# A change to a kernel

A Trainium2 kernel in Tile. Each change is traced through the code before it is run; then its result is given, and at the end why.

## The inputs

From the reference program:

~~~python
D_MODEL = 1024
BATCH = 1
SEQ = 1024
DEPTH = 1
CHUNK = 64
QBLOCK = 128
D_CONV = D_MODEL
CONV_WIDTH = 31
N_DIFF_HEADS = 8
DIFF_HEAD_DIM = 64
D_ATTN = N_DIFF_HEADS * 2 * DIFF_HEAD_DIM
ROPE_DIM = DIFF_HEAD_DIM // 4
ROPE_THETA = 500000.0
N_BRANCHES = 2
EPS = 1e-6
SPLITS = (2 * D_CONV, D_CONV, D_ATTN, D_ATTN, D_ATTN, D_ATTN, N_BRANCHES * D_MODEL)
D_IN = sum(SPLITS)
kernel_name = "hybrid_conformer_diffattn_gated_block"
_first_inputs = setup_inputs
_narrow_inputs = setup_inputs
_drawn_inputs = setup_inputs
def setup_inputs(seed: int = 0) -> dict:
    key = jax.random.key(seed)
    ks = jax.random.split(key, 20)
    f32 = jnp.float32
    nrm = lambda k, shape, s: jax.random.normal(k, shape, f32) * s
    x = jax.random.normal(ks[0], (BATCH, SEQ, D_MODEL), f32)
    positions = jnp.broadcast_to(jnp.arange(SEQ, dtype=jnp.int32)[None, :], (BATCH, SEQ))
    return {
        "x": x,
        "positions": positions,
        "g_pre": 1.0 + nrm(ks[1], (DEPTH, D_MODEL), 0.02),
        "w_in": nrm(ks[2], (DEPTH, D_MODEL, D_IN), D_MODEL ** -0.5),
        "conv_w": nrm(ks[3], (DEPTH, CONV_WIDTH, 1, D_CONV), CONV_WIDTH ** -0.5),
        "conv_b": nrm(ks[4], (DEPTH, D_CONV), 0.02),
        "ln_g": 1.0 + nrm(ks[5], (DEPTH, D_CONV), 0.02),
        "ln_b": nrm(ks[6], (DEPTH, D_CONV), 0.02),
        "w_conv_proj": nrm(ks[7], (DEPTH, D_CONV, D_MODEL), D_CONV ** -0.5),
        "lambda_q1": nrm(ks[8], (DEPTH, DIFF_HEAD_DIM), 0.1),
        "lambda_k1": nrm(ks[9], (DEPTH, DIFF_HEAD_DIM), 0.1),
        "lambda_q2": nrm(ks[10], (DEPTH, DIFF_HEAD_DIM), 0.1),
        "lambda_k2": nrm(ks[11], (DEPTH, DIFF_HEAD_DIM), 0.1),
        "g_subln": 1.0 + nrm(ks[12], (DEPTH, 2 * DIFF_HEAD_DIM), 0.02),
        "w_attn_proj": nrm(ks[13], (DEPTH, D_ATTN, D_MODEL), D_ATTN ** -0.5),
        "w_out": nrm(ks[14], (DEPTH, D_MODEL, D_MODEL), D_MODEL ** -0.5),
        "g_post": 1.0 + nrm(ks[15], (DEPTH, D_MODEL), 0.02),
    }
def setup_inputs(seed=0):
    import zlib
    import numpy as np
    out = dict(_first_inputs(seed))
    spreads = {}
    factors = {'conv_b': 3.013,
     'ln_g': 4.856,
     'ln_b': 5.613,
     'lambda_k1': 8.0,
     'lambda_q2': 8.0,
     'g_subln': 5.957,
     'g_post': 4.043}
    for name, (base, spread) in spreads.items():
        noise = np.random.default_rng([zlib.crc32(name.encode()), seed]).standard_normal(out[name].shape)
        drawn = base * np.exp(spread * noise) if base else spread * noise
        out[name] = __import__('jax').numpy.asarray(drawn.astype(out[name].dtype))
    for name, factor in factors.items():
        out[name] = (out[name] * factor).astype(out[name].dtype)
    return out
def setup_inputs(seed=0):
    out = dict(_narrow_inputs(seed))
    wider = {'ln_g': 4.75, 'ln_b': 4.12, 'g_subln': 4.81, 'g_post': 3.31}
    for name, times in wider.items():
        mean = out[name].mean()
        out[name] = (mean + times * (out[name] - mean)).astype(out[name].dtype)
    return out
def setup_inputs(seed=0):
    import zlib
    import numpy as np
    out = dict(_drawn_inputs(seed))
    spreads = {}
    factors = {}
    for name, (base, spread) in spreads.items():
        noise = np.random.default_rng([zlib.crc32(name.encode()), seed]).standard_normal(out[name].shape)
        drawn = base * np.exp(spread * noise) if base else spread * noise
        out[name] = __import__('jax').numpy.asarray(drawn.astype(out[name].dtype))
    for name, factor in factors.items():
        out[name] = (out[name] * factor).astype(out[name].dtype)
    return out
~~~

## The kernel

This version passes the check below. Parts that the changes do not touch are left out, as marked.

~~~python
import math
from contextlib import ExitStack
import numpy as np
import concourse.bass as bass
import concourse.tile as tile
from concourse import bass_utils, mybir
from concourse.masks import make_identity
from concourse._compat import with_exitstack
F32 = mybir.dt.float32
F32R = mybir.dt.float32r
I32 = mybir.dt.int32
AF = mybir.ActivationFunctionType
# ... lines 13 to 16 left out
P = 128
D = 1024
T = 1024
NT = T // P
H = 8
HD = 64
ROPE = 16
CHUNK = 64
TAPS = 31
PAD = TAPS - 1
EPS = 1e-6
# ... lines 28 to 30 left out
HALF = 512
OFF_A, OFF_B, OFF_GA, OFF_Q, OFF_K, OFF_V, OFF_GB, OFF_MA, OFF_MB = (
    0, 1024, 2048, 3072, 4096, 5120, 6144, 7168, 8192)
def weight_blocks():
    blocks = []
    for p in range(4):
        maps = [(2 * p + i // 2, i % 2) for i in range(4)]
        q0 = [OFF_Q + h * P + m * HD for h, m in maps]
        k0 = [OFF_K + h * P + m * HD for h, m in maps]
        rope = [b + half * 8 + j for half in range(2) for j in range(8) for b in q0 + k0]
        rest = [b + d for b in q0 + k0 for d in range(ROPE, HD)]
        blocks.append((("qk", p, 0), rope, range(8)))
        for n in range(3):
            blocks.append((("qk", p, n + 1), rest[n * P:(n + 1) * P], range(8)))
        cols = list(range(OFF_V + p * 256, OFF_V + (p + 1) * 256))
        blocks.append((("v", p, 0), cols, range(0, 4)))
        blocks.append((("v", p, 1), cols, range(4, 8)))
    for name, off in (("a", OFF_A), ("b", OFF_B), ("ga", OFF_GA), ("gb", OFF_GB),
                      ("ma", OFF_MA), ("mb", OFF_MB)):
        for i in range(8):
            blocks.append(((name, i), list(range(off + i * P, off + (i + 1) * P)), range(8)))
    return blocks
@with_exitstack
def block_kernel(ctx, tc, x, positions, vecs, conv_w, lambdas, g_subln, g_post,
                 w_in, w_cp, w_ap, w_out, out):
    nc = tc.nc
    sb = lambda name, bufs=1: ctx.enter_context(tc.tile_pool(name=name, bufs=bufs))
# ... lines 58 to 65 stand in the diff
        return tc.high_priority(offset=-n)
    def psum_g():
# ... lines 68 to 81 stand in the diff
    make_identity(nc, ident)
    ones_d = const.tile([P, P], F32, name="ones_d")
    nc.vector.memset(ones_d, 1.0 / D)
    ones_e = const.tile([P, P], F32, name="ones_e")
    nc.vector.memset(ones_e, 1.0 / P)
    vec = const.tile([P, 4, 8], F32, name="vec")
    cw = const.tile([P, 8, TAPS], F32, name="cw")
    gsub = const.tile([P, 1], F32, name="gsub")
    lamv = const.tile([P, 4, HD], F32, name="lamv")
    posi = apool.tile(blk, I32, name="posi", tag="wtH", bufs=2)
    nc.sync.dma_start(out=vec, in_=vecs)
    def load_small():
        nc.sync.dma_start(out=posi, in_=positions.broadcast_to([P, T]))
        nc.sync.dma_start(out=cw, in_=conv_w)
        nc.sync.dma_start(out=gsub, in_=g_subln)
        nc.sync.dma_start(out=lamv, in_=lambdas.broadcast_to([P, 4 * HD]).rearrange("p (a b) -> p a b", a=4))
    epst = const.tile([P, 1], F32, name="epst")
    nc.vector.memset(epst, EPS)
    def rsqrt_small(v, r):
        shp = [v.shape[0], v.shape[1]]
        q = tmp_pool.tile(shp, F32, name="rq", bufs=2)
        nc.vector.reciprocal(out=q, in_=v)
        y = tmp_pool.tile(shp, F32, name="ry", bufs=2)
        nc.scalar.activation(out=y, in_=q, func=AF.Sqrt)
        nc.vector.tensor_tensor(out=q, in0=y, in1=y, op=ALU.mult)
        nc.vector.tensor_tensor(out=q, in0=q, in1=v, op=ALU.mult)
        nc.vector.tensor_scalar(out=q, in0=q, scalar1=-0.5, scalar2=1.5, op0=ALU.mult, op1=ALU.add)
        nc.vector.tensor_tensor(out=r, in0=y, in1=q, op=ALU.mult)
    wsrc = {}
    for i, (key, _, _) in enumerate(weight_blocks()):
        wsrc[key] = w_in[i]
    for i in range(8):
# ... lines 114 to 123 stand in the diff
    order += [("ma", i) for i in range(8)]
    order += [("ga", i) for i in range(8)]
    order += [("cp", i) for i in range(8)]
# ... lines 127 to 143 stand in the diff
            load_weight()
        r = loaded.pop(key)
        while nextw[0] < len(order) and len(loaded) < AHEAD - 1:
            load_weight()
        return r
    def product(acc, lH, lL, rH, rL, n=8):
        for d in range(n):
            a, b, c, e = lH(d), lL(d), rH(d), rL(d)
            nc.tensor.matmul(acc, a, c, start=(d == 0), stop=False)
            nc.tensor.matmul(acc, a, e, start=False, stop=False)
            nc.tensor.matmul(acc, b, c, start=False, stop=(d == n - 1))
    def project(key, rhs, hh, acc=None):
        wH, wL = key
        if acc is None:
            acc = psum_g()
        sl = slice(hh * HALF, (hh + 1) * HALF)
        product(acc, lambda d: wH[:, d * P:(d + 1) * P], lambda d: wL[:, d * P:(d + 1) * P],
                lambda d: rhs[0][d][:, sl], lambda d: rhs[1][d][:, sl])
        return acc
    hH = [hpool.tile(blk, F32R, name="hH", tag="h") for _ in range(8)]
    hL = [hpool.tile(blk, F32R, name="hL", tag="h") for _ in range(8)]
    ss = const.tile([P, 8], F32, name="ss")
    rx = const.tile([P, 8], F32, name="rx")
    load_weight()
    for g in range(2):
        for t in range(4 * g, 4 * g + 4):
            junk = apool.tile(blk, F32, name="junk", tag="wtL", bufs=2)
            nc.scalar.activation(out=junk, in_=xt[t], func=AF.Square, accum_out=ss[:, t:t + 1])
        gs = slice(4 * g, 4 * g + 4)
        nc.vector.tensor_scalar(out=ss[:, gs], in0=ss[:, gs], scalar1=1.0 / D, scalar2=EPS,
                                op0=ALU.mult, op1=ALU.add)
        rsqrt_small(ss[:, gs], rx[:, gs])
        for t in range(4 * g, 4 * g + 4):
            nc.vector.tensor_scalar(out=xt[t], in0=xt[t], scalar1=rx[:, t:t + 1], scalar2=None, op0=ALU.mult)
        sl = slice(g * HALF, (g + 1) * HALF)
        for d in range(8):
            pt = psum_s()[:, 0, :]
            for j in range(4):
                nc.tensor.transpose(out=pt[:, j * P:(j + 1) * P], in_=xt[4 * g + j][:, d * P:(d + 1) * P],
                                    identity=ident)
            nc.scalar.activation(out=hH[d][:, sl], in_=pt, func=AF.Copy, scale=vec[:, 0, d:d + 1])
            nc.vector.scalar_tensor_tensor(out=hL[d][:, sl], in0=pt, scalar=vec[:, 0, d:d + 1],
                                           in1=hH[d].bitcast(F32)[:, sl], op0=ALU.mult, op1=ALU.subtract)
# ... lines 187 to 193 stand in the diff
    nc.vector.tensor_tensor(out=lam[:, 2:3], in0=lam[:, 1:2], in1=lam[:, 0:1], op=ALU.subtract)
    nc.vector.tensor_scalar(out=lam[:, 2:3], in0=lam[:, 2:3], scalar1=-LAMBDA_INIT, scalar2=None, op0=ALU.add)
# ... lines 196 to 202 stand in the diff
    col = const.tile([P, 4], F32, name="col")
# ... lines 204 to 210 stand in the diff
    nc.vector.tensor_tensor(out=patf2, in0=patf2, in1=ident, op=ALU.mult)
    nc.vector.tensor_reduce(out=col[:, 1:2], in_=patf2, op=ALU.add, axis=AX.X)
    nc.vector.memset(col[0:64, 2:3], HD ** -0.5)
    nc.vector.memset(col[64:128, 2:3], 1.0)
    nc.vector.memset(col[0:64, 3:4], 1.0)
# ... lines 216 to 223 stand in the diff
    PI = 3.1415925
    MAGIC = 12582912.0
    nc.vector.tensor_copy(out=ang, in_=posi)
    nc.vector.tensor_scalar(out=ang, in0=ang, scalar1=col[:, 0:1], scalar2=None, op0=ALU.mult)
    nc.vector.tensor_scalar(out=kk, in0=ang, scalar1=1.0 / (2 * math.pi), scalar2=MAGIC, op0=ALU.mult, op1=ALU.add)
    nc.vector.tensor_scalar(out=kk, in0=kk, scalar1=-MAGIC, scalar2=None, op0=ALU.add)
    for c in (C1, C2, C3):
        nc.vector.scalar_tensor_tensor(out=ang, in0=kk, scalar=-c, in1=ang, op0=ALU.mult, op1=ALU.add)
    nc.vector.tensor_scalar(out=ang, in0=ang, scalar1=PI, scalar2=-PI, op0=ALU.min, op1=ALU.max)
    nc.scalar.activation(out=kk, in_=ang, func=AF.Abs)
    nc.vector.tensor_scalar(out=kk, in0=kk, scalar1=-1.0, scalar2=math.pi / 2, op0=ALU.mult, op1=ALU.add)
    nc.scalar.activation(out=sin, in_=ang, func=AF.Sin, scale=col[:, 3:4])
    nc.scalar.activation(out=cos, in_=kk, func=AF.Sin)
    nc.vector.tensor_scalar(out=sin, in0=sin, scalar1=col[:, 1:2], scalar2=None, op0=ALU.mult)
    nc.vector.tensor_scalar(out=cos, in0=cos, scalar1=col[:, 1:2], scalar2=None, op0=ALU.mult)
    qk_rope = [dram.tile([P, T], F32, name=f"qk_rope{p}") for p in range(4)]
# ... lines 240 to 269 stand in the diff
        vL = [apool.tile([P, 4, 256], F32R, name="vL", tag="v", bufs=4) for _ in range(2)]
        ws = (w0, w1)
        for t2 in range(4):
            acc = psum_g().rearrange("p (a b) -> p a b", a=2)
            for u in range(2):
                sl = slice((2 * t2 + u) * P, (2 * t2 + u + 1) * P)
                product(acc[:, u, :],
                        lambda d: hH[d][:, sl], lambda d: hL[d][:, sl],
                        lambda d: ws[d // 4][0][:, (d % 4) * 256:(d % 4 + 1) * 256],
                        lambda d: ws[d // 4][1][:, (d % 4) * 256:(d % 4 + 1) * 256])
            g, o = t2 // 2, (t2 % 2) * 2
            nc.scalar.copy(out=vH[g][:, o:o + 2, :], in_=acc)
            nc.vector.tensor_tensor(out=vL[g][:, o:o + 2, :], in0=acc, in1=vH[g].bitcast(F32)[:, o:o + 2, :],
# ... lines 283 to 302 stand in the diff
        st = [stacks(p, 2 * hh + m) for m in range(2)]
        vH, vL = vt[p]
        vs = slice(hh * P, (hh + 1) * P)
        o = apool.tile(blk, F32, name="o", tag="o", bufs=1)
        for j in range(4):
            nb = 2 * j + 2
            wtH = [apool.tile([P, 4, 256], F32R, name="wtH", tag="wtH", bufs=2) for _ in range((nb + 3) // 4)]
            wtL = [apool.tile([P, 4, 256], F32R, name="wtL", tag="wtL", bufs=2) for _ in range((nb + 3) // 4)]
            for u in range(2):
                i = 2 * j + u
                n = (i + 1) * P
                qs = slice(i * P, (i + 1) * P)
                nm = tmp_pool.tile([P, 2], F32, name="nm")
                Z = tmp_pool.tile([P, 2], F32, name="Z")
                es = []
                if n <= HALF:
                    s = psum_s()
                    views = [s[:, m:m + 1, :n] for m in range(2)]
                else:
                    views = [psum_s()[:, :, :n // 2] for m in range(2)]
                for m in range(2):
                    k, qh, ql = st[m]
                    sv = views[m]
                    c, w = sv.shape[1], sv.shape[2]
                    for a in range(c):
                        ks = slice(a * w, (a + 1) * w)
                        nc.tensor.matmul(sv[:, a, :], qh[:, qs], k[:, ks], start=True, stop=False)
                        nc.tensor.matmul(sv[:, a, :], ql[:, qs], k[:, ks], start=False, stop=True)
# ... lines 331 to 337 stand in the diff
                rz = tmp_pool.tile([P, 2], F32, name="rz")
                nc.vector.reciprocal(out=rz, in_=Z)
                nc.vector.tensor_tensor(out=rz[:, 1:2], in0=rz[:, 1:2], in1=neglam, op=ALU.mult)
                nc.scalar.activation(out=es[1][:, :n], in_=es[1][:, :n], func=AF.Copy, scale=rz[:, 1:2])
                nc.vector.scalar_tensor_tensor(out=es[0][:, :n], in0=es[0][:, :n], scalar=rz[:, 0:1],
                                               in1=es[1][:, :n], op0=ALU.mult, op1=ALU.add)
                for g in range((i + 4) // 4):
                    nk = min(4, i + 1 - 4 * g)
                    pt = ps.tile([P, 4, P], F32, name="ps_t", tag="t", bufs=1)
                    for b in range(nk):
                        kb = 4 * g + b
                        nc.tensor.transpose(out=pt[:, b, :], in_=es[0][:, kb * P:(kb + 1) * P], identity=ident)
                    us = slice(u * P, (u + 1) * P)
                    nc.scalar.copy(out=wtH[g][:, :nk, us], in_=pt[:, :nk, :])
                    nc.vector.tensor_tensor(out=wtL[g][:, :nk, us], in0=pt[:, :nk, :],
                                            in1=wtH[g].bitcast(F32)[:, :nk, us], op=ALU.subtract)
            g, b = (nb - 1) // 4, (nb - 1) % 4
            nc.gpsimd.memset(wtH[g].bitcast(F32)[:, b, 0:P], 0.0)
            nc.gpsimd.memset(wtL[g].bitcast(F32)[:, b, 0:P], 0.0)
            av = ps.tile([P, 256], F32, name="ps_av", tag="av", bufs=1)
            product(av, lambda d: vH[d // 4][:, d % 4, vs], lambda d: vL[d // 4][:, d % 4, vs],
                    lambda d: wtH[d // 4][:, d % 4, :], lambda d: wtL[d // 4][:, d % 4, :], n=nb)
# ... lines 360 to 379 stand in the diff
    nc.vector.tensor_scalar(out=orow, in0=orow, scalar1=EPS, scalar2=None, op0=ALU.add)
# ... lines 381 to 431 stand in the diff
        nc.sync.dma_start(out=o, in_=o_dram[h])
        r = block("or")
        nc.sync.dma_start(out=r, in_=ors_dram[h:h + 1, :].broadcast_to([P, T]))
        nc.vector.scalar_tensor_tensor(out=o, in0=o, scalar=gsub, in1=r, op0=ALU.mult, op1=ALU.mult)
        w = weight(("gb", h))
        a, b = block("ogH", F32R), block("ogL", F32R)
        for hh in range(2):
            sl = slice(hh * HALF, (hh + 1) * HALF)
            acc = project(w, hT, hh)
            sg = halftile("sg")
            nc.scalar.activation(out=sg, in_=acc, func=AF.Silu)
            nc.vector.tensor_tensor(out=o[:, sl], in0=o[:, sl], in1=sg, op=ALU.mult)
        nc.scalar.copy(out=a, in_=o)
# ... lines 445 to 450 stand in the diff
        for hh in range(2):
            acc = project(w, hT, hh)
            th = halftile("th")
            nc.scalar.activation(out=th, in_=acc, func=AF.Tanh, scale=0.5)
            ths.append(th)
        w = weight(("ap", i))
        yb = block("yb")
        for hh in range(2):
            acc = project(w, (ogH, ogL), hh)
# ... lines 460 to 516 stand in the diff
            sg = halftile("sg")
            nc.scalar.activation(out=sg, in_=acc, func=AF.Silu)
            nc.vector.tensor_tensor(out=c[:, sl], in0=c[:, sl], in1=sg, op=ALU.mult)
        nc.scalar.copy(out=a, in_=c)
        nc.gpsimd.tensor_tensor(out=b, in0=c, in1=a.bitcast(F32), op=ALU.subtract)
        zH.append(a)
        zL.append(b)
    yH, yL = [], []
    for i in range(8):
        w = weight(("cp", i))
        yb = block("ybr")
# ... lines 528 to 534 stand in the diff
            nc.vector.scalar_tensor_tensor(out=t[:, sl], in0=t[:, sl], scalar=1.0, in1=acc, op0=ALU.add, op1=ALU.mult)
            nc.gpsimd.tensor_tensor(out=t[:, sl], in0=t[:, sl], in1=yb[:, sl], op=ALU.add)
            nc.scalar.copy(out=a[:, sl], in_=t[:, sl])
            nc.gpsimd.tensor_tensor(out=b[:, sl], in0=t[:, sl], in1=a.bitcast(F32)[:, sl], op=ALU.subtract)
        yH.append(a)
# ... lines 540 to 553 stand in the diff
        xr = upool.tile(blk, F32, name="xr", tag="u")
        nc.sync.dma_start(out=xr, in_=x[ts, :])
        acc = psum_s()
        s2 = tmp_pool.tile([P, 2], F32, name="s2")
        for n in range(2):
            nsl = slice(n * HALF, (n + 1) * HALF)
            product(acc[:, n, :], lambda d: yH[d][:, ts], lambda d: yL[d][:, ts],
                    lambda d: woH[d][:, nsl], lambda d: woL[d][:, nsl])
            junk = halftile("junk")
            nc.scalar.activation(out=junk, in_=acc[:, n, :], func=AF.Square, accum_out=s2[:, n:n + 1])
        v = tmp_pool.tile([P, 1], F32, name="v1")
        nc.vector.tensor_tensor(out=v, in0=s2[:, 0:1], in1=s2[:, 1:2], op=ALU.add)
        nc.vector.tensor_scalar(out=v, in0=v, scalar1=0.25 / D, scalar2=EPS, op0=ALU.mult, op1=ALU.add)
        r = tmp_pool.tile([P, 1], F32, name="r1")
        rsqrt_small(v, r)
        nc.vector.tensor_scalar(out=r, in0=r, scalar1=0.5, scalar2=None, op0=ALU.mult)
        for n in range(2):
            nsl = slice(n * HALF, (n + 1) * HALF)
            res = halftile("res")
            nc.vector.scalar_tensor_tensor(out=res, in0=acc[:, n, :], scalar=r, in1=gp[:, nsl],
                                           op0=ALU.mult, op1=ALU.mult)
            nc.vector.tensor_tensor(out=res, in0=res, in1=xr[:, nsl], op=ALU.add)
            nc.sync.dma_start(out=out[ts, nsl], in_=res)
def kernel(**inputs):
    import concourse.bacc as _bacc
# ... lines 579 to 582 left out
    w_in = np.stack([w[list(tiles)][:, :, cols].transpose(1, 0, 2).reshape(P, -1)
                     for _, cols, tiles in weight_blocks()])
    square = lambda m: cont(m.reshape(8, P, 8, P).transpose(2, 1, 0, 3).reshape(8, P, D))
    arrays = {
        "x": cont(a["x"][0]),
        "positions": cont(a["positions"]),
        "vecs": cont(np.stack([a[n][0].reshape(8, P).T for n in ("g_pre", "conv_b", "ln_g", "ln_b")], axis=1)),
        "conv_w": cont(a["conv_w"][0, :, 0].reshape(TAPS, 8, P).transpose(2, 1, 0)),
# ... lines 591 to 596 left out
        "w_out": cont(a["w_out"][0].reshape(8, P, D)),
    }
    nc = _bacc.Bacc("TRN2", target_bir_lowering=False, num_devices=1)
    args = [nc.dram_tensor(n, v.shape, mybir.dt.from_np(v.dtype), kind="ExternalInput").ap()
            for n, v in arrays.items()]
    args.append(nc.dram_tensor("out", (T, D), F32, kind="ExternalOutput").ap())
# ... lines 603 to 605 left out
    return r.results[0]["out"].reshape(1, T, D)
~~~

## The check

Each version is built for the chip and then run in the instruction-level simulator with its race detector on. The run must end, and the outputs must be finite and agree with the reference within bounds. A version can fail by a data race, a semaphore race, a deadlock, NaN or inf, wrong values, a read of memory that it has not written, or a refusal by the build. The simulator fills memory that was never written with NaN and refuses most reads of bytes that still belong to an earlier tile. Tile gives a tile its slot at its first write; tiles of one tag take their slots in the order in which the code first writes them, while other ready work may be reordered; a deadlock over slots is found when the kernel is built. The race detector takes semaphore waits and drains, with what follows from them, as order. Queue order serves between TensorE's matmuls and transposes, except in the row-tile case below; on another engine it does not order a compute instruction's write after an earlier compute instruction's read, whatever the distance. It also counts as data races, when nothing orders them, two engines on one PSUM bank and 32-partition quadrant, reads included; two matmuls from different row tiles of one tiling mode into one bank and quadrant; and two Pool instructions in which different Q7 cores both read or both write the same 16 partitions, the cores being counted from each operand's start partition. A wait on an engine's compute instruction covers its earlier compute instructions. Most reads of SBUF or PSUM bytes last written under another tensor's name are refused, padding included.

## Change 1, to the kernel above

~~~diff
--- before.py
+++ after.py
@@ -58,8 +58,10 @@
     const = sb("const")
     hpool = sb("hpool", 16)
     wpool = sb("wpool", 2)
-    half = sb("half", 4)
+    half = sb("half", 6)
     tmp_pool = sb("tiny", 4)
+    upool = sb("upool", 2)
+    cpool = sb("cpool", 1)
     dram = ctx.enter_context(tc.tile_pool(name="dram", bufs=1, space=DRAM))
     ps = ctx.enter_context(tc.tile_pool(name="ps", bufs=2, space=PSUM))
     def low(n):
@@ -68,14 +70,16 @@
         return ps.tile([P, HALF], F32, name="ps_g", tag="g", bufs=2)
     def psum_s():
         return ps.tile([P, 2, HALF], F32, name="ps_s", tag="s", bufs=2)
-    def halftile(name="hf"):
-        return half.tile([P, HALF], F32, name=name, tag="hf")
+    def halftile(name="hf", tag="hf", bufs=4):
+        return half.tile([P, HALF], F32, name=name, tag=tag, bufs=bufs)
+    def sidetile(name):
+        return halftile(name, "ha", 4)
     apool_cm = tc.tile_pool(name="attn", bufs=1)
     apool = apool_cm.__enter__()
     blk = [P, D]
     xt = []
     for t in range(NT):
-        xx = apool.tile(blk, F32, name="xt", tag="Q" if t < 6 else "e", bufs=6 if t < 6 else 3)
+        xx = apool.tile(blk, F32, name="xt", **(dict(tag="Q", bufs=4) if t < 4 else dict(tag="v", bufs=4)))
         nc.sync.dma_start(out=xx, in_=x[t * P:(t + 1) * P, :])
         xt.append(xx)
     ident = const.tile([P, P], F32, name="ident")
@@ -114,10 +118,14 @@
         wsrc[("ap", i)] = w_ap[i]
         wsrc[("cp", i)] = w_cp[i]
     order = []
+    order += [("qk", 0, n) for n in range(4)] + [("v", 0, 0), ("v", 0, 1)]
     for p in range(4):
-        order += [("qk", p, n) for n in range(4)] + [("v", p, 0), ("v", p, 1)]
-    for i in range(8):
-        order += [("b", i), ("a", i)]
+        order += [("b", 2 * p), ("a", 2 * p)]
+        if p < 3:
+            order += [("qk", p + 1, n) for n in range(4)]
+        order += [("b", 2 * p + 1), ("a", 2 * p + 1)]
+        if p < 3:
+            order += [("v", p + 1, 0), ("v", p + 1, 1)]
     order += [("gb", i) for i in range(8)]
     for i in range(8):
         order += [("mb", i), ("ap", i)]
@@ -127,17 +135,19 @@
     loaded = {}
     nextw = [0]
     AHEAD = 2
+    def split(src, wH, wL, eng=None):
+        raw = wpool.tile(blk, F32, name="wraw", tag="wr")
+        nc.sync.dma_start(out=raw, in_=src)
+        nc.scalar.copy(out=wH, in_=raw)
+        (eng or nc.gpsimd).tensor_tensor(out=wL, in0=raw, in1=wH.bitcast(F32), op=ALU.subtract)
     def load_weight():
         if nextw[0] >= len(order):
             return
         key = order[nextw[0]]
         nextw[0] += 1
-        raw = wpool.tile(blk, F32, name="wraw", tag="wr")
-        nc.sync.dma_start(out=raw, in_=wsrc[key])
+        wL = wpool.tile(blk, F32R, name="wL", tag="wL")
         wH = wpool.tile(blk, F32R, name="wH", tag="wH")
-        nc.scalar.copy(out=wH, in_=raw)
-        wL = wpool.tile(blk, F32R, name="wL", tag="wL")
-        nc.gpsimd.tensor_tensor(out=wL, in0=raw, in1=wH.bitcast(F32), op=ALU.subtract)
+        split(wsrc[key], wH, wL)
         loaded[key] = (wH, wL)
     def weight(key):
         while key not in loaded:
@@ -187,7 +197,7 @@
     hT = (hH, hL)
     load_small()
     lam = const.tile([P, 4], F32, name="lam")
-    ltmp = apool.tile([P, 2, HD], F32, name="ltmp", tag="st", bufs=2)
+    ltmp = half.tile([P, 2, HD], F32, name="ltmp", tag="hf", bufs=4)
     nc.vector.tensor_tensor(out=ltmp, in0=lamv[:, 0::2, :], in1=lamv[:, 1::2, :], op=ALU.mult)
     nc.vector.tensor_reduce(out=lam[:, 0:2], in_=ltmp, op=ALU.add, axis=AX.X)
     nc.scalar.activation(out=lam[:, 0:2], in_=lam[:, 0:2], func=AF.Exp)
@@ -196,7 +206,7 @@
     neglam = lam[:, 2:3]
     nc.vector.tensor_scalar(out=gsub, in0=gsub, scalar1=1.0 - LAMBDA_INIT, scalar2=None, op0=ALU.mult)
     nc.vector.tensor_scalar(out=cw, in0=cw, scalar1=0.5, scalar2=None, op0=ALU.mult)
-    pat = apool.tile([P, 2, 8, 8], F32, name="pat", tag="st", bufs=2)
+    pat = half.tile([P, 2, 8, 8], F32, name="pat", tag="hf", bufs=4)
     for j in range(8):
         f = float(np.float32(THETA) ** np.float32(-(2.0 * j) / ROPE))
         nc.gpsimd.memset(pat[:, :, j, :], f)
@@ -204,7 +214,7 @@
     patf = pat.rearrange("p a b c -> p (a b c)")
     nc.vector.tensor_tensor(out=patf, in0=patf, in1=ident, op=ALU.mult)
     nc.vector.tensor_reduce(out=col[:, 0:1], in_=patf, op=ALU.add, axis=AX.X)
-    pat2 = apool.tile([P, 16, 8], F32, name="pat2", tag="st", bufs=2)
+    pat2 = half.tile([P, 16, 8], F32, name="pat2", tag="hf", bufs=4)
     nc.gpsimd.memset(pat2[:, :, 0:4], HD ** -0.5)
     nc.gpsimd.memset(pat2[:, :, 4:8], 1.0)
     patf2 = pat2.rearrange("p a b -> p (a b)")
@@ -216,8 +226,8 @@
     nc.vector.memset(col[64:128, 3:4], -1.0)
     cos = apool.tile(blk, F32, name="cos", tag="cos")
     sin = apool.tile(blk, F32, name="sin", tag="sin")
-    ang = apool.tile(blk, F32, name="ang", tag="K", bufs=3)
-    kk = apool.tile(blk, F32, name="kk", tag="K", bufs=3)
+    ang = apool.tile(blk, F32, name="ang", tag="K", bufs=2)
+    kk = apool.tile(blk, F32, name="kk", tag="K", bufs=2)
     C1 = 6.28125
     C2 = float(np.float32(2 * math.pi - C1))
     C3 = float(np.float32(2 * math.pi - C1 - C2))
@@ -240,30 +250,34 @@
     qk_rest = [dram.tile([3 * P, T], F32, name=f"qk_rest{p}") for p in range(4)]
     o_dram = [dram.tile([P, T], F32, name=f"o_dram{h}") for h in range(H)]
     yb_dram = [dram.tile([P, T], F32, name=f"yb_dram{i}") for i in range(8)]
+    u_dram = [dram.tile([P, T], F32, name=f"u_dram{i}") for i in range(8)]
+    ta_dram = [dram.tile([P, T], F32, name=f"ta_dram{i}") for i in range(8)]
+    mu_dram = dram.tile([1, T], F32, name="mu_dram")
     cv_dram = [dram.tile([P, T], F32, name=f"cv_dram{i}") for i in range(8)]
     oss_dram = dram.tile([H, T], F32, name="oss_dram")
     ors_dram = dram.tile([H, T], F32, name="ors_dram")
     var_dram = dram.tile([1, T], F32, name="var_dram")
     rs_dram = dram.tile([1, T], F32, name="rs_dram")
     vt = {}
-    def qkv(p):
+    def qk(p):
         for n in range(4):
             w = weight(("qk", p, n))
-            st = apool.tile(blk, F32, name="qkst", tag="st", bufs=2)
+            dst = qk_rope[p] if n == 0 else qk_rest[p][(n - 1) * P:n * P]
             for hh in range(2):
                 sl = slice(hh * HALF, (hh + 1) * HALF)
                 acc = project(w, hT, hh)
+                st = halftile("qkst")
                 if n == 0:
                     t = halftile("ropet")
                     nc.vector.tensor_tensor(out=t[64:128], in0=acc[0:64], in1=sin[0:64, sl], op=ALU.mult)
                     nc.vector.tensor_tensor(out=t[0:64], in0=acc[64:128], in1=sin[64:128, sl], op=ALU.mult)
-                    nc.vector.tensor_tensor(out=st[:, sl], in0=acc, in1=cos[:, sl], op=ALU.mult)
-                    nc.gpsimd.tensor_tensor(out=st[:, sl], in0=st[:, sl], in1=t, op=ALU.add)
+                    nc.vector.tensor_tensor(out=st, in0=acc, in1=cos[:, sl], op=ALU.mult)
+                    nc.gpsimd.tensor_tensor(out=st, in0=st, in1=t, op=ALU.add)
                 else:
-                    s = (HD ** -0.5, col[:, 2:3], 1.0)[n - 1]
-                    nc.scalar.activation(out=st[:, sl], in_=acc, func=AF.Copy, scale=s)
-            dst = qk_rope[p] if n == 0 else qk_rest[p][(n - 1) * P:n * P]
-            nc.sync.dma_start(out=dst, in_=st)
+                    sc = (HD ** -0.5, col[:, 2:3], 1.0)[n - 1]
+                    nc.scalar.activation(out=st, in_=acc, func=AF.Copy, scale=sc)
+                nc.sync.dma_start(out=dst[:, sl], in_=st)
+    def values(p):
         w0 = weight(("v", p, 0))
         w1 = weight(("v", p, 1))
         vH = [apool.tile([P, 4, 256], F32R, name="vH", tag="v", bufs=4) for _ in range(2)]
@@ -283,20 +297,24 @@
                                     op=ALU.subtract)
         vt[p] = (vH, vL)
     def stacks(p, i):
-        kr = apool.tile(blk, F32, name="kraw", tag="kraw", bufs=1)
-        ql = apool.tile(blk, F32R, name="ql", tag="Q", bufs=6)
-        for dup in range(2):
-            for dst, m, base in ((kr, 4 + i, 192), (ql.bitcast(F32), i, 0)):
-                r0 = dup * 64
-                nc.sync.dma_start(out=dst[r0:r0 + ROPE], in_=qk_rope[p][m::8, :])
-                nc.sync.dma_start(out=dst[r0 + ROPE:r0 + 64],
-                                  in_=qk_rest[p][base + 48 * i:base + 48 * (i + 1), :])
-        k = apool.tile(blk, F32R, name="kst", tag="K", bufs=3)
-        nc.scalar.copy(out=k, in_=kr)
-        nc.gpsimd.tensor_tensor(out=k[64:128], in0=kr[64:128], in1=k.bitcast(F32)[64:128], op=ALU.subtract)
-        qh = apool.tile(blk, F32R, name="qh", tag="Q", bufs=6)
-        nc.scalar.copy(out=qh, in_=ql.bitcast(F32))
-        nc.gpsimd.tensor_tensor(out=ql, in0=ql.bitcast(F32), in1=qh.bitcast(F32), op=ALU.subtract)
+        k = apool.tile(blk, F32R, name="kst", tag="K", bufs=2)
+        qh = apool.tile(blk, F32R, name="qh", tag="Q", bufs=4)
+        ql = apool.tile(blk, F32R, name="ql", tag="Q", bufs=4)
+        for c in range(2):
+            sl = slice(c * HALF, (c + 1) * HALF)
+            raws = []
+            for m, base in ((4 + i, 192), (i, 0)):
+                raw = sidetile("qkraw")
+                for r0 in (0, 64):
+                    nc.sync.dma_start(out=raw[r0:r0 + ROPE], in_=qk_rope[p][m::8, sl])
+                    nc.sync.dma_start(out=raw[r0 + ROPE:r0 + 64],
+                                      in_=qk_rest[p][base + 48 * i:base + 48 * (i + 1), sl])
+                raws.append(raw)
+            nc.scalar.copy(out=k[:, sl], in_=raws[0])
+            nc.gpsimd.tensor_tensor(out=k[64:128, sl], in0=raws[0][64:128], in1=k.bitcast(F32)[64:128, sl],
+                                    op=ALU.subtract)
+            nc.scalar.copy(out=qh[:, sl], in_=raws[1])
+            nc.gpsimd.tensor_tensor(out=ql[:, sl], in0=raws[1], in1=qh.bitcast(F32)[:, sl], op=ALU.subtract)
         return k, qh, ql
     def head(p, hh):
         h = 2 * p + hh
@@ -331,7 +349,7 @@
                     nc.vector.memset(sv[0:64, c - 1, w - 64:w], NEG)
                     nc.vector.tensor_reduce(out=nm[:, m:m + 1], in_=sv, op=ALU.max,
                                             axis=AX.XY, negate=True)
-                    e = apool.tile(blk, F32, name="e", tag="e", bufs=3)
+                    e = apool.tile(blk, F32, name="e", tag="e", bufs=4)
                     nc.scalar.activation(out=e[:, :n].rearrange("p (a b) -> p a b", a=c), in_=sv, func=AF.Exp,
                                          bias=nm[:, m:m + 1], accum_out=Z[:, m:m + 1])
                     es.append(e)
@@ -360,20 +378,52 @@
             nc.scalar.copy(out=o[:, j * 256:(j + 1) * 256], in_=av)
         nc.sync.dma_start(out=o_dram[h], in_=o)
         for c in range(2):
-            row = halftile("row")
+            row = sidetile("row")
             sl = slice(c * HALF, (c + 1) * HALF)
-            sq = halftile("osq")
+            sq = sidetile("osq")
             nc.gpsimd.tensor_tensor(out=sq, in0=o[:, sl], in1=o[:, sl], op=ALU.mult)
             pr = ps.tile([P, HALF], F32, name="ps_r", tag="t", bufs=1)
             nc.tensor.matmul(pr, ones_e, sq, start=True, stop=True)
             nc.scalar.copy(out=row[0:1, :], in_=pr[0:1, :])
             nc.sync.dma_start(out=oss_dram[h:h + 1, sl], in_=row[0:1, :])
-    qkv(0)
+    LOW = 20000
+    def glu(i):
+        w = weight(("b", i))
+        ths = []
+        for hh in range(2):
+            acc = project(w, hT, hh)
+            th = halftile("th")
+            nc.scalar.activation(out=th, in_=acc, func=AF.Tanh, scale=0.5)
+            ths.append(th)
+        w = weight(("a", i))
+        for hh in range(2):
+            acc = project(w, hT, hh)
+            nc.vector.scalar_tensor_tensor(out=ths[hh], in0=ths[hh], scalar=1.0, in1=acc, op0=ALU.add, op1=ALU.mult)
+            nc.sync.dma_start(out=u_dram[i][:, hh * HALF:(hh + 1) * HALF], in_=ths[hh])
+        with low(LOW):
+            conv(i)
+    def conv(i):
+        u = upool.tile([P, PAD + T], F32, name="u", tag="u")
+        nc.gpsimd.memset(u[:, 0:PAD], 0.0)
+        nc.sync.dma_start(out=u[:, PAD:], in_=u_dram[i])
+        a = cpool.tile(blk, F32, name="cv", tag="c")
+        nc.vector.tensor_scalar(out=a, in0=u[:, 0:T], scalar1=cw[:, i, 0:1], scalar2=vec[:, 1, i:i + 1],
+                                op0=ALU.mult, op1=ALU.add)
+        for k in range(1, TAPS):
+            nc.vector.scalar_tensor_tensor(out=a, in0=u[:, k:k + T], scalar=cw[:, i, k:k + 1], in1=a,
+                                           op0=ALU.mult, op1=ALU.add)
+        nc.sync.dma_start(out=cv_dram[i], in_=a)
+    qk(0)
+    values(0)
     for p in range(4):
         head(p, 0)
         head(p, 1)
+        glu(2 * p)
         if p < 3:
-            qkv(p + 1)
+            qk(p + 1)
+        glu(2 * p + 1)
+        if p < 3:
+            values(p + 1)
     orow = tmp_pool.tile([P, HD], F32, name="orow", bufs=1)
     orr = tmp_pool.tile([P, HD], F32, name="orr", bufs=1)
     nc.sync.dma_start(out=orow, in_=oss_dram.rearrange("h (a b) -> (h a) b", b=HD))
@@ -381,51 +431,9 @@
     rsqrt_small(orow, orr)
     nc.sync.dma_start(out=ors_dram.rearrange("h (a b) -> (h a) b", b=HD), in_=orr)
     apool_cm.__exit__(None, None, None)
-    upool = sb("upool", 3)
-    bpool = sb("bpool", 22)
+    bpool = sb("bpool", 21)
     def block(name, dt=F32):
         return bpool.tile(blk, dt, name=name, tag="b")
-    us = []
-    total = None
-    CONV_LOW = 3000
-    state = {}
-    def glu(i):
-        wb = weight(("b", i))
-        u = upool.tile([P, PAD + T], F32, name="u", tag="u")
-        nc.gpsimd.memset(u[:, 0:PAD], 0.0)
-        ths = []
-        for hh in range(2):
-            acc = project(wb, hT, hh)
-            th = halftile("th")
-            nc.scalar.activation(out=th, in_=acc, func=AF.Tanh, scale=0.5)
-            ths.append(th)
-        wa = weight(("a", i))
-        for hh in range(2):
-            acc = project(wa, hT, hh)
-            nc.vector.scalar_tensor_tensor(out=u[:, PAD + hh * HALF:PAD + (hh + 1) * HALF], in0=ths[hh], scalar=1.0,
-                                           in1=acc, op0=ALU.add, op1=ALU.mult)
-        return u
-    tot = block("tot")
-    def conv(ids, uu):
-        accs = [block("cv") for _ in ids]
-        for k in range(TAPS):
-            for i, u, a in zip(ids, uu, accs):
-                if k == 0:
-                    nc.vector.tensor_scalar(out=a, in0=u[:, 0:T], scalar1=cw[:, i, 0:1], scalar2=vec[:, 1, i:i + 1],
-                                            op0=ALU.mult, op1=ALU.add)
-                else:
-                    nc.vector.scalar_tensor_tensor(out=a, in0=u[:, k:k + T], scalar=cw[:, i, k:k + 1], in1=a,
-                                                   op0=ALU.mult, op1=ALU.add)
-        for i, a in zip(ids, accs):
-            if i == 0:
-                nc.gpsimd.tensor_copy(out=tot, in_=a)
-            else:
-                nc.gpsimd.tensor_tensor(out=tot, in0=tot, in1=a, op=ALU.add)
-            nc.sync.dma_start(out=cv_dram[i], in_=a)
-    for i in range(8):
-        u = glu(i)
-        with low(CONV_LOW):
-            conv([i], [u])
     ogH, ogL = [], []
     for h in range(8):
         o = block("o")
@@ -445,6 +453,45 @@
         nc.gpsimd.tensor_tensor(out=b, in0=o, in1=a.bitcast(F32), op=ALU.subtract)
         ogH.append(a)
         ogL.append(b)
+    if True:
+        tot = block("tot")
+        nc.sync.dma_start(out=tot, in_=cv_dram[0])
+        for i in range(1, 8):
+            c = (cpool, upool)[i % 2].tile(blk, F32, name="cvs", tag="cu"[i % 2])
+            nc.sync.dma_start(out=c, in_=cv_dram[i])
+            nc.vector.tensor_tensor(out=tot, in0=tot, in1=c, op=ALU.add)
+        for hh in range(2):
+            sl = slice(hh * HALF, (hh + 1) * HALF)
+            pm = psum_s()[:, 0, :]
+            nc.tensor.matmul(pm, ones_d, tot[:, sl], start=True, stop=True)
+            row = sidetile("row")
+            nc.scalar.copy(out=row[0:1, :], in_=pm[0:1, :])
+            nc.sync.dma_start(out=mu_dram[:, sl], in_=row[0:1, :])
+        mu = upool.tile(blk, F32, name="mu", tag="u")
+        nc.sync.dma_start(out=mu, in_=mu_dram.broadcast_to([P, T]))
+        for i in range(8):
+            c = cpool.tile(blk, F32, name="cvr", tag="c")
+            nc.sync.dma_start(out=c, in_=cv_dram[i])
+            nc.vector.tensor_tensor(out=c, in0=c, in1=mu, op=ALU.subtract)
+            if i == 0:
+                nc.scalar.activation(out=tot, in_=c, func=AF.Square)
+            else:
+                sq = upool.tile(blk, F32, name="sq", tag="u")
+                nc.scalar.activation(out=sq, in_=c, func=AF.Square)
+                nc.vector.tensor_tensor(out=tot, in0=tot, in1=sq, op=ALU.add)
+        for hh in range(2):
+            row = sidetile("row")
+            sl = slice(hh * HALF, (hh + 1) * HALF)
+            pm = psum_s()[:, 0, :]
+            nc.tensor.matmul(pm, ones_d, tot[:, sl], start=True, stop=True)
+            nc.scalar.copy(out=row[0:1, :], in_=pm[0:1, :])
+            nc.sync.dma_start(out=var_dram[:, sl], in_=row[0:1, :])
+        vcol = tmp_pool.tile([P, 8], F32, name="vcol", bufs=1)
+        vr = tmp_pool.tile([P, 8], F32, name="vr", bufs=1)
+        nc.sync.dma_start(out=vcol, in_=var_dram.rearrange("o (a b) -> (o a) b", b=8))
+        nc.vector.tensor_scalar(out=vcol, in0=vcol, scalar1=EPS, scalar2=None, op0=ALU.add)
+        rsqrt_small(vcol, vr)
+        nc.sync.dma_start(out=rs_dram.rearrange("o (a b) -> (o a) b", b=8), in_=vr)
     for i in range(8):
         w = weight(("mb", i))
         ths = []
@@ -460,57 +507,27 @@
             nc.vector.scalar_tensor_tensor(out=yb[:, hh * HALF:(hh + 1) * HALF], in0=ths[hh], scalar=1.0,
                                            in1=acc, op0=ALU.add, op1=ALU.mult)
         nc.sync.dma_start(out=yb_dram[i], in_=yb)
-    ta = []
     for i in range(8):
         w = weight(("ma", i))
-        t = block("ta")
         for hh in range(2):
             acc = project(w, hT, hh)
-            nc.scalar.activation(out=t[:, hh * HALF:(hh + 1) * HALF], in_=acc, func=AF.Tanh, scale=0.5)
-        ta.append(t)
-    mu = block("mu")
-    for hh in range(2):
-        sl = slice(hh * HALF, (hh + 1) * HALF)
-        pm = psum_s()[:, 0, :]
-        nc.tensor.matmul(pm, ones_d, tot[:, sl], start=True, stop=True)
-        nc.scalar.copy(out=mu[:, sl], in_=pm)
-    cvs = []
-    vsum = tot
-    for i in range(8):
-        c = block("cvr") if i < 7 else upool.tile(blk, F32, name="cvr", tag="u")
-        nc.sync.dma_start(out=c, in_=cv_dram[i])
-        nc.vector.tensor_tensor(out=c, in0=c, in1=mu, op=ALU.subtract)
-        if i == 0:
-            vsum = block("vsum")
-            nc.scalar.activation(out=vsum, in_=c, func=AF.Square)
-        else:
-            sq = block("sq")
-            nc.scalar.activation(out=sq, in_=c, func=AF.Square)
-            nc.gpsimd.tensor_tensor(out=vsum, in0=vsum, in1=sq, op=ALU.add)
-        cvs.append(c)
-    for hh in range(2):
-        row = halftile("row")
-        sl = slice(hh * HALF, (hh + 1) * HALF)
-        pm = psum_s()[:, 0, :]
-        nc.tensor.matmul(pm, ones_d, vsum[:, sl], start=True, stop=True)
-        nc.scalar.copy(out=row[0:1, :], in_=pm[0:1, :])
-        nc.sync.dma_start(out=var_dram[:, sl], in_=row[0:1, :])
-    vcol = tmp_pool.tile([P, 8], F32, name="vcol", bufs=1)
-    vr = tmp_pool.tile([P, 8], F32, name="vr", bufs=1)
-    nc.sync.dma_start(out=vcol, in_=var_dram.rearrange("o (a b) -> (o a) b", b=8))
-    nc.vector.tensor_scalar(out=vcol, in0=vcol, scalar1=EPS, scalar2=None, op0=ALU.add)
-    rsqrt_small(vcol, vr)
-    nc.sync.dma_start(out=rs_dram.rearrange("o (a b) -> (o a) b", b=8), in_=vr)
+            th = halftile("th")
+            nc.scalar.activation(out=th, in_=acc, func=AF.Tanh, scale=0.5)
+            nc.sync.dma_start(out=ta_dram[i][:, hh * HALF:(hh + 1) * HALF], in_=th)
+    mu = upool.tile(blk, F32, name="mu2", tag="u")
+    nc.sync.dma_start(out=mu, in_=mu_dram.broadcast_to([P, T]))
     rs = upool.tile(blk, F32, name="rs", tag="u")
     nc.sync.dma_start(out=rs, in_=rs_dram.broadcast_to([P, T]))
     zH, zL = [], []
     for i in range(8):
-        c = cvs[i]
-        nc.gpsimd.tensor_tensor(out=c, in0=c, in1=rs, op=ALU.mult)
+        c = cpool.tile(blk, F32, name="cvr", tag="c")
+        nc.sync.dma_start(out=c, in_=cv_dram[i])
+        nc.vector.tensor_tensor(out=c, in0=c, in1=mu, op=ALU.subtract)
+        nc.vector.tensor_tensor(out=c, in0=c, in1=rs, op=ALU.mult)
         nc.scalar.activation(out=c, in_=c, func=AF.Silu, scale=vec[:, 2, i:i + 1], bias=vec[:, 3, i:i + 1])
         w = weight(("ga", i))
         a = block("zH", F32R)
-        b = block("zL", F32R) if i < 6 else upool.tile(blk, F32R, name="zL", tag="u")
+        b = block("zL", F32R)
         for hh in range(2):
             sl = slice(hh * HALF, (hh + 1) * HALF)
             acc = project(w, hT, hh)
@@ -528,7 +545,8 @@
         nc.sync.dma_start(out=yb, in_=yb_dram[i])
         a = hpool.tile(blk, F32R, name="yH", tag="h")
         b = hpool.tile(blk, F32R, name="yL", tag="h")
-        t = ta[i]
+        t = block("tar")
+        nc.sync.dma_start(out=t, in_=ta_dram[i])
         for hh in range(2):
             sl = slice(hh * HALF, (hh + 1) * HALF)
             acc = project(w, (zH, zL), hh)
@@ -540,14 +558,11 @@
         yL.append(b)
     woH, woL = [], []
     for d in range(8):
-        raw = wpool.tile(blk, F32, name="wraw", tag="wr")
-        nc.sync.dma_start(out=raw, in_=w_out[d])
         a, b = block("woH", F32R), block("woL", F32R)
-        nc.scalar.copy(out=a, in_=raw)
-        nc.gpsimd.tensor_tensor(out=b, in0=raw, in1=a.bitcast(F32), op=ALU.subtract)
+        split(w_out[d], a, b, (nc.vector, nc.gpsimd)[d % 2])
         woH.append(a)
         woL.append(b)
-    gp = upool.tile(blk, F32, name="gp", tag="u")
+    gp = cpool.tile(blk, F32, name="gp", tag="c")
     nc.sync.dma_start(out=gp, in_=g_post.broadcast_to([P, D]))
     for t in range(NT):
         ts = slice(t * P, (t + 1) * P)
~~~

### Trace

1. Hunks in diff order.
   - Pools: `half` default 6, new `upool` (2) and `cpool` (1) opened before `apool`.
   - `halftile` takes tag and bufs; `sidetile` uses tag "ha", 4.
   - `xt` goes to tags "Q" (4) and "v" (4).
   - `order` is interleaved; `split` is factored out of `load_weight`.
   - `ltmp`, `pat`, `pat2` move to "hf"; `ang`, `kk` to "K" with 2.
   - New `u_dram`, `ta_dram`, `mu_dram`; `qkv` splits into `qk` and `values`.
   - `stacks` works by halves through "ha"; "e" has 4; head rows use "ha".
   - `glu` and `conv` run inside the head loop, conv at low priority.
   - `bpool` is 21; the norm goes through DRAM and is recomputed; `ta` goes through DRAM.
   - `w_out` uses `split`; `gp` is in `cpool`.

2. Space, in bytes per partition.
   - const: 3·512 + 128 + 992 + 1024, plus six small tiles at 32, is 3872.
   - hpool 65536; wpool 3·2·4096 = 24576; half (4+4)·2048 = 16384.
   - tiny: rq and ry 1024, nm/Z/rz 384, orow/orr 512, vcol/vr 64, s2/v1/r1 384, total 2368.
   - upool 2·4224 = 8448; cpool 4096.
   - apool slots: Q 4, v 4, e 4, wtH 2, wtL 2, K 2, cos, sin, o, that is 21·4096 = 86016.
   - Sum 211296. The Trainium skill's SBUF page gives about 208 KiB usable. It fits with about 1,500 spare.
   - bpool is also 21·4096 and replaces apool, so the tail has the same peak. The old peak by the same count was 211040.

3. Pool nesting: `upool` and `cpool` are opened before `apool_cm`, and `bpool` after `apool_cm.__exit__`. Conv tiles that outlive the attention section therefore do not sit in the freed area. Closed.

4. Does `order` match consumption? The code consumes qk0 ×4, v0 ×2; then for each p: b2p, a2p, qk(p+1), b2p+1, a2p+1, v(p+1). The list is built in that order. For p=3 both `if p < 3` drop out, leaving b6, a6, b7, a7. Then gb, mb/ap, ma, ga and cp follow as the tail calls them. A mismatch would make `weight` load extra keys and exhaust two slots; there is none.

5. Weight slots: `w0 = weight(v0)` prefetches v1, and `w1 = weight(v1)` prefetches the next key, a third tile in a tag of two. Can this lock? The third wH is first written after w0's release, and w0's readers are the v matmuls. These need w0, w1, hT, psum_g and v slots, none of which depends on the third load; other ready work may pass it. In `glu`, b is fully projected before `weight(("a", i))` prefetches into its slot. `wL` being requested before `wH` is harmless, since they are different tags and a slot is taken at first write.

6. Tags in apool.
   - Q: xt 0..3, then per head qh, ql, qh, ql, which is exactly 4; the next head waits for the previous score matmuls only.
   - K: ang and kk die at the `cos` and `sin` activations, then two kst per head.
   - v: xt 4..7 die at the transposes, then vH ×2 and vL ×2. `values(p + 1)` is called after `head(p, 1)`, so vt[p]'s readers precede it.
   - e: two per row, 4 slots. No cycle in any of them.

7. `stacks`: for p=0, i=0, `qk_rope[p][4::8, sl]` is 16 rows into raw[0:16] and raw[64:80], and 48 rows at base 192 go into raw[16:64] and raw[80:128]. All 128 rows by 512 columns are written before `nc.scalar.copy(out=k[:, sl]...)`. The last i=3 uses rows 7, 15, ... and 192+144..383, inside 384. k, qh and ql get both halves. The ql matmul sees q minus its high part, as before.

8. Pool core question: `raws[0][64:128]` is read from start partition 64, and the slot may next become `osq`, written by Pool from partition 0. The Trainium skill's GPSIMD page says consecutive Pool instructions do not order different cores and asks for a semaphore wait. Is there one? A new tile in the slot depends on the old tile's release, which depends on all its accessors, and Tile emits the wait across that. The k subtract reads and writes k at 64 with both inputs at 64, and only ScalarE writes k elsewhere. For the reused slot and for k, closed.

9. "ha" demand: two raws per half, or a row and an osq; 4 slots suffice. "hf" demand: st plus ropet, or two ths plus a following project; `weight` takes no hf tile. Four suffice.

10. `qk` writes `st` per half and stores `dst[:, sl]`, so both halves of each DRAM tile are written before `stacks` reads them. The rope products take one PSUM and one SBUF input on VectorE, which is legal, and the Pool add has SBUF operands only.

11. `glu` / `conv`: the two DMAs fill u_dram[i] halves 0:512 and 512:1024, then u[:, 30:1054] is loaded and u[:, 0:30] zeroed. Tap 0 reads 0:1024, tap 15 reads 15:1039, tap 30 reads 30:1054; all are written. The 0.5 of the gate stays in `cw`, scaled before. u has 2 slots, c has 1; each conv needs one of each and ends with a DMA to cv_dram, so it always progresses. Low priority delays it without adding a dependency backwards.

12. Tail in "u" and "c". `"cu"[i % 2]` pairs cpool with "c" for even i and upool with "u" for odd i. Conv tiles of these tags come first in code order and need nothing from the tail. Then `mu` holds one u slot while each `sq` uses the other. Would sq i=2 wait for mu's slot by rotation? Slots come from a free pool, so a freed sq slot serves. After the loop mu and the last sq die, then mu2 and rs take both. `c` is held by one cvr at a time through its last reader, the Pool subtract, then by gp. xr follows mu2 and rs.

13. "b" slots, 21: og 16 plus o and or, at most 18; tot plus 16 og plus yb, 18; zH/zL 16 plus ybr and tar, 18. wo tiles come after tar 7 in tag order and may wait for z, whose readers (cp) do not need wo. No cycle.

14. Norm arithmetic: tot is the sum of eight cv blocks; `ones_d` holds 1/1024, so row 0 is the mean, stored per half in mu_dram and broadcast back. tot is then overwritten by the Square of i=0, after the mean matmuls have read it, an order tracked as a write after a read. The z loop recomputes (cv − mu)·rs and applies ln_g, ln_b in Silu, the same function as before. PSUM tags stay g 2, s 4, t 1, av 1, eight banks.

15. ta_dram halves are written by `th` and read whole by `tar`; `(t + 1)·acc + yb` is unchanged. In `split`, `nc.vector` on even d takes SBUF operands that all start at partition 0, so the cross-quadrant hang of the VectorE page does not arise.

16. Weighing: no certain fault was found. The tightest points are the about 1,500 spare bytes (step 2) and the mu/sq sharing of two slots (step 12). The riskiest new access is the conv read up to u[:, 1054], closed by `nc.sync.dma_start(out=u[:, PAD:], in_=u_dram[i])`. The forecast is a pass.

Verdict before the run: it passes the check (chance of passing: 85 in 100).

### Result

The version passed the check.

## Why change 1 passed

A near version was refused by the build:

~~~text
ValueError: Not enough space for pool "attn" with 93 kb per partition, max_allocated=0 in MemoryType.SB. There was 89.5 kb per partition left
  Pool allocated at kernel.py:76
  line 614, in kernel: block_kernel(tc, *args)
~~~

From that version to this one (the hunks that bear on the fault; 9 others are left out):

~~~diff
--- before.py
+++ after.py
@@ -71,6 +71,8 @@
     def psum_s():
         return ps.tile([P, 2, HALF], F32, name="ps_s", tag="s", bufs=2)
-    def halftile(name="hf"):
-        return half.tile([P, HALF], F32, name=name, tag="hf")
+    def halftile(name="hf", tag="hf", bufs=4):
+        return half.tile([P, HALF], F32, name=name, tag=tag, bufs=bufs)
+    def sidetile(name):
+        return halftile(name, "ha", 4)
     apool_cm = tc.tile_pool(name="attn", bufs=1)
     apool = apool_cm.__enter__()
@@ -78,5 +80,5 @@
     xt = []
     for t in range(NT):
-        xx = apool.tile(blk, F32, name="xt", tag="Q" if t < 6 else "e", bufs=6 if t < 6 else 3)
+        xx = apool.tile(blk, F32, name="xt", **(dict(tag="Q", bufs=4) if t < 4 else dict(tag="v", bufs=4)))
         nc.sync.dma_start(out=xx, in_=x[t * P:(t + 1) * P, :])
         xt.append(xx)
@@ -135,5 +137,5 @@
     AHEAD = 2
     def split(src, wH, wL, eng=None):
-        raw = wL.bitcast(F32)
+        raw = wpool.tile(blk, F32, name="wraw", tag="wr")
         nc.sync.dma_start(out=raw, in_=src)
         nc.scalar.copy(out=wH, in_=raw)
@@ -144,6 +146,6 @@
         key = order[nextw[0]]
         nextw[0] += 1
-        wL = wpool.tile(blk, F32R, name="wL", tag="wL", bufs=3)
-        wH = wpool.tile(blk, F32R, name="wH", tag="wH", bufs=2)
+        wL = wpool.tile(blk, F32R, name="wL", tag="wL")
+        wH = wpool.tile(blk, F32R, name="wH", tag="wH")
         split(wsrc[key], wH, wL)
         loaded[key] = (wH, wL)
@@ -196,5 +198,5 @@
     load_small()
     lam = const.tile([P, 4], F32, name="lam")
-    ltmp = apool.tile([P, 2, HD], F32, name="ltmp", tag="st", bufs=2)
+    ltmp = half.tile([P, 2, HD], F32, name="ltmp", tag="hf", bufs=4)
     nc.vector.tensor_tensor(out=ltmp, in0=lamv[:, 0::2, :], in1=lamv[:, 1::2, :], op=ALU.mult)
     nc.vector.tensor_reduce(out=lam[:, 0:2], in_=ltmp, op=ALU.add, axis=AX.X)
@@ -205,5 +207,5 @@
     nc.vector.tensor_scalar(out=gsub, in0=gsub, scalar1=1.0 - LAMBDA_INIT, scalar2=None, op0=ALU.mult)
     nc.vector.tensor_scalar(out=cw, in0=cw, scalar1=0.5, scalar2=None, op0=ALU.mult)
-    pat = apool.tile([P, 2, 8, 8], F32, name="pat", tag="st", bufs=2)
+    pat = half.tile([P, 2, 8, 8], F32, name="pat", tag="hf", bufs=4)
     for j in range(8):
         f = float(np.float32(THETA) ** np.float32(-(2.0 * j) / ROPE))
@@ -213,5 +215,5 @@
     nc.vector.tensor_tensor(out=patf, in0=patf, in1=ident, op=ALU.mult)
     nc.vector.tensor_reduce(out=col[:, 0:1], in_=patf, op=ALU.add, axis=AX.X)
-    pat2 = apool.tile([P, 16, 8], F32, name="pat2", tag="st", bufs=2)
+    pat2 = half.tile([P, 16, 8], F32, name="pat2", tag="hf", bufs=4)
     nc.gpsimd.memset(pat2[:, :, 0:4], HD ** -0.5)
     nc.gpsimd.memset(pat2[:, :, 4:8], 1.0)
@@ -225,6 +227,6 @@
     cos = apool.tile(blk, F32, name="cos", tag="cos")
     sin = apool.tile(blk, F32, name="sin", tag="sin")
-    ang = apool.tile(blk, F32, name="ang", tag="K", bufs=3)
-    kk = apool.tile(blk, F32, name="kk", tag="K", bufs=3)
+    ang = apool.tile(blk, F32, name="ang", tag="K", bufs=2)
+    kk = apool.tile(blk, F32, name="kk", tag="K", bufs=2)
     C1 = 6.28125
     C2 = float(np.float32(2 * math.pi - C1))
@@ -295,21 +298,22 @@
         vt[p] = (vH, vL)
     def stacks(p, i):
-        k = apool.tile(blk, F32R, name="kst", tag="K", bufs=3)
-        ql = apool.tile(blk, F32R, name="ql", tag="Q", bufs=6)
-        for dst, m, base in ((k.bitcast(F32), 4 + i, 192), (ql.bitcast(F32), i, 0)):
-            for r0 in (0, 64):
-                nc.sync.dma_start(out=dst[r0:r0 + ROPE], in_=qk_rope[p][m::8, :])
-                nc.sync.dma_start(out=dst[r0 + ROPE:r0 + 64],
-                                  in_=qk_rest[p][base + 48 * i:base + 48 * (i + 1), :])
+        k = apool.tile(blk, F32R, name="kst", tag="K", bufs=2)
+        qh = apool.tile(blk, F32R, name="qh", tag="Q", bufs=4)
+        ql = apool.tile(blk, F32R, name="ql", tag="Q", bufs=4)
         for c in range(2):
             sl = slice(c * HALF, (c + 1) * HALF)
-            hi = half.tile([P, HALF], F32R, name="khi", tag="hf")
-            nc.scalar.copy(out=hi[64:128], in_=k.bitcast(F32)[64:128, sl])
-            nc.scalar.copy(out=k[0:64, sl], in_=k.bitcast(F32)[0:64, sl])
-            nc.gpsimd.tensor_tensor(out=k[64:128, sl], in0=k.bitcast(F32)[64:128, sl],
-                                    in1=hi.bitcast(F32)[64:128], op=ALU.subtract)
-        qh = apool.tile(blk, F32R, name="qh", tag="Q", bufs=6)
-        nc.scalar.copy(out=qh, in_=ql.bitcast(F32))
-        nc.gpsimd.tensor_tensor(out=ql, in0=ql.bitcast(F32), in1=qh.bitcast(F32), op=ALU.subtract)
+            raws = []
+            for m, base in ((4 + i, 192), (i, 0)):
+                raw = sidetile("qkraw")
+                for r0 in (0, 64):
+                    nc.sync.dma_start(out=raw[r0:r0 + ROPE], in_=qk_rope[p][m::8, sl])
+                    nc.sync.dma_start(out=raw[r0 + ROPE:r0 + 64],
+                                      in_=qk_rest[p][base + 48 * i:base + 48 * (i + 1), sl])
+                raws.append(raw)
+            nc.scalar.copy(out=k[:, sl], in_=raws[0])
+            nc.gpsimd.tensor_tensor(out=k[64:128, sl], in0=raws[0][64:128], in1=k.bitcast(F32)[64:128, sl],
+                                    op=ALU.subtract)
+            nc.scalar.copy(out=qh[:, sl], in_=raws[1])
+            nc.gpsimd.tensor_tensor(out=ql[:, sl], in0=raws[1], in1=qh.bitcast(F32)[:, sl], op=ALU.subtract)
         return k, qh, ql
     def head(p, hh):
@@ -346,5 +350,5 @@
                     nc.vector.tensor_reduce(out=nm[:, m:m + 1], in_=sv, op=ALU.max,
                                             axis=AX.XY, negate=True)
-                    e = apool.tile(blk, F32, name="e", tag="e", bufs=3)
+                    e = apool.tile(blk, F32, name="e", tag="e", bufs=4)
                     nc.scalar.activation(out=e[:, :n].rearrange("p (a b) -> p a b", a=c), in_=sv, func=AF.Exp,
                                          bias=nm[:, m:m + 1], accum_out=Z[:, m:m + 1])
@@ -383,5 +387,4 @@
             nc.scalar.copy(out=row[0:1, :], in_=pr[0:1, :])
             nc.sync.dma_start(out=oss_dram[h:h + 1, sl], in_=row[0:1, :])
-    tot = const.tile(blk, F32, name="tot")
     LOW = 20000
     def glu(i):
~~~

The change could most easily have broken on SBUF space. The message states the rule: a pool must fit in what the earlier pools leave.

In the near version, "attn" held Q 6, v 4, e 3, K 3, wtH 2, wtL 2, cos, sin and o. That is 23 slots of 4 KiB, or 92 KiB, and `tag="st", bufs=2` added two slots of 512 bytes. The total is the message's 93 kb, against 89.5 left.

The passing lines are `tag="Q", bufs=4`, `tag="K", bufs=2` and `ltmp`, `pat`, `pat2` moved to `tag="hf"`. They cut 3 slots and the 1 KiB, while `tag="e", bufs=4` adds one slot back. Their sum is Q 4 + v 4 + e 4 + K 2 + wtH 2 + wtL 2 + 3 = 21 slots, 84 KiB.

The space outside also moved:
- `wraw` with two wL slots instead of three adds 4 KiB net.
- `half` goes from 6 tiles of 2 KiB to 4 + 4, which adds 4 KiB.
- Dropping `tot` from `const` returns 4 KiB.

So about 85.5 KiB is left for 84 KiB. The four-slot Q still suffices, because one head's two `stacks` calls need exactly qh, ql, qh, ql.

On a chip. No chip run of this version is shown, and a pass in the simulator leaves that open.

The trace in hindsight. The forecast was right. Step 2 decided it: its 21 slots, 86016 bytes, and total of 211296 recount correctly, as does its old peak of 211040. Its about 1,500 spare bytes agree with the 1.5 KiB that the near message implies. Step 16 names the conv read as riskiest, while the near run shows that space was the tight place; step 16 does list it among the tightest points. The pass settles the slot doubts of steps 5, 6, 12 and 13, since a deadlock over slots is found when the kernel is built; it settles the Pool-core doubt of step 8 for the checker only.

To carry over. When a change moves tiles between pools and alters `bufs`, sum every pool open at the same time, slot by slot per tag, and check that each reduced tag still covers the tiles held at once.
